# A change to a kernel

A Trainium2 kernel in Tile. Each change is traced through the code before it is run; then its result is given, and at the end why.

## The inputs

From the reference program:

~~~python
D_MODEL = 1024
BATCH = 1
SEQ = 512
DEPTH = 1
DEC_BATCH = 8
DEC_SEQ = 8
PAST_LEN = 1024
PAGE_SIZE = 128
N_DA_HEADS = 4
DA_DK = 64
DA_DV = 128
DA_WIDTH = N_DA_HEADS * DA_DV
QK_WIDTH = N_DA_HEADS * 2 * DA_DK
N_SG_GROUPS = 4
SG_CH = (D_MODEL - DA_WIDTH) // N_SG_GROUPS
SG_WIDTH = N_SG_GROUPS * SG_CH
CHUNK = 128
IN_WIDTH = 2 * QK_WIDTH + DA_WIDTH + 2 * SG_WIDTH
MIX_WIDTH = DA_WIDTH + SG_WIDTH
N_BUCKETS = 32
MAX_DISTANCE = 128
Q_BLOCK = 128
N_EXPERT_GROUPS = 4
EXPERTS_PER_GROUP = 4
N_EXPERTS = N_EXPERT_GROUPS * EXPERTS_PER_GROUP
TOP_K_IN_GROUP = 2
D_EXPERT = 512
N_MOD = 6
EPS = 1e-6
kernel_name = "hymba_diffattn_gmlp_hmoe_step"
_first_inputs = setup_inputs
_narrow_inputs = setup_inputs
~~~

The reference program's inputs, by name, type and shape:

~~~text
x_prompt: float32 [1, 512, 1024]
x_sample: float32 [8, 8, 1024]
c_prompt: float32 [1, 1024]
c_sample: float32 [8, 1024]
cache_k: float32 [80, 1, 128, 4, 128]
cache_v: float32 [80, 1, 128, 4, 128]
page_table: int32 [8, 8]
w_ada: float32 [1, 1024, 6144]
b_ada: float32 [1, 6144]
w_in: float32 [1, 1024, 2560]
w_o: float32 [1, 1024, 1024]
lam_q1: float32 [1, 64]
lam_k1: float32 [1, 64]
lam_q2: float32 [1, 64]
lam_k2: float32 [1, 64]
g_subln: float32 [1, 128]
rel_bias: float32 [32, 4]
g_sg_ln: float32 [1, 4, 128]
b_sg_ln: float32 [1, 4, 128]
w_s: float32 [1, 4, 128, 128]
b_s: float32 [1, 4, 128]
w_rg: float32 [1, 1024, 4]
b_rg: float32 [1, 4]
w_re: float32 [1, 1024, 16]
b_re: float32 [1, 16]
w_gate: float32 [1, 16, 1024, 512]
w_up: float32 [1, 16, 1024, 512]
w_down: float32 [1, 16, 512, 1024]
g_final: float32 [1024]
~~~

## The kernel

This version passes the check below. Parts that the changes do not touch are left out, as marked.

~~~python
import math
from contextlib import ExitStack
import numpy as np
import concourse.bass as bass
import concourse.tile as tile
from concourse import mybir
from concourse._compat import with_exitstack
F32 = mybir.dt.float32
F32R = mybir.dt.float32r
I32 = mybir.dt.int32
AF = mybir.ActivationFunctionType
ALU = mybir.AluOpType
AX = mybir.AxisListType
PSUM = bass.MemoryType.PSUM
DRAM = bass.MemoryType.DRAM
# ... lines 16 to 21 left out
W0P = 776
NBIG = 4
NMID = 6
NSMALL = NMID + 3
# ... lines 26 to 38 stand in the diff
    n = np.maximum(n, 0)
    nf = np.maximum(n, 1).astype(np.float32)
    large = MAX_EXACT + (np.log(nf / np.float32(MAX_EXACT)) / np.float32(np.log(128 / MAX_EXACT))
                         * np.float32(32 - MAX_EXACT)).astype(np.int32)
    large = np.minimum(large, 31)
    return np.where(n < MAX_EXACT, n, large)
class _Cols:
    def __init__(self):
        self.parts = []
        self.at = {}
        self.n = 0
    def add(self, name, a):
        a = np.asarray(a, np.float32)
        full = np.zeros((128, a.shape[1]), np.float32)
        full[:a.shape[0]] = a
        self.at[name] = (self.n, self.n + a.shape[1], a.shape[0])
        self.parts.append(full)
        self.n += a.shape[1]
def _constants():
# ... lines 58 to 73 left out
    c.add("pair", np.concatenate([row + 1, row + NTOK + 1], 1))
# ... lines 75 to 77 left out
    c.add("iota_e", np.tile(np.arange(16), (128, 1)))
# ... lines 79 to 102 left out
@with_exitstack
def step_kernel(ctx, tc, a, dbg=None):
    nc = tc.nc
    (x_prompt, x_sample, c_prompt, c_sample, cache_k, cache_v, page_table, w_ada, b_ada, w_in, w_o,
# ... lines 107 to 114 stand in the diff
    banks = ctx.enter_context(ExitStack())
    con = pool("con")
    dram = pool("dram", space=DRAM)
    def ring(p, n, tag):
# ... lines 119 to 128 left out
    vslot = ring(pool("rv", 3, first), 2048, "v")
# ... lines 130 to 141 left out
    def rows_of(row, n, parts=128):
        return bass.AP(tensor=row.tensor, offset=row.offset, ap=[[0, parts], [1, n]])
    blob = con.tile([128, _CONST.shape[1]], F32, name="blob")
    startt = vslot("startt")
    def C(name):
# ... lines 147 to 169 stand in the diff
        while live:
            ready = [done.get(s[1], math.inf) if not isinstance(s[1], float) else s[1] for s in live]
            n = next((n for n, t in enumerate(ready) if t <= clock), None)
            if n is None:
                clock = min(ready)
                assert clock < math.inf, [s[1] for s in live]
                continue
            try:
                wait = next(live[n][0])
                live[n][1] = clock + wait if isinstance(wait, (int, float)) else wait
# ... lines 180 to 192 left out
    for g in range(4):
        row = b_ada[0:1, g // 2 * 1024 + g % 2 * 128:]
        A.dma_start(bias0[32 * g:32 * g + 32],
                    bass.AP(tensor=row.tensor, offset=row.offset, ap=[[0, 32], [256, 4], [1, 128]]))
    ident, ones = C("ident"), C("ones")
    mhalf = con.tile([128, 8], F32, name="mhalf")
    G.memset(mhalf, -0.5)
    def rsqrt(src, parts, n, scale):
# ... lines 201 to 203 left out
        G.tensor_tensor(r[:parts, :n], t[:parts, :n], mhalf[:parts, :n], op=ALU.pow)
        return r[:parts, :n]
    def split(raw, h, l):
        A.copy(h, raw)
        return V.tensor_tensor(l, raw, h, op=ALU.subtract)
# ... lines 209 to 215 left out
    V.tensor_scalar(ce, ce, 1.0, None, op0=ALU.add)
# ... lines 217 to 219 left out
    def ada_rows(pm, n, tile_of):
        for k in range(8):
            for g in range(4):
                T.matmul(pm[32 * g:32 * g + 32, :n], cT[:, k, :], tile_of(k)[:, g * n:(g + 1) * n],
# ... lines 224 to 227 left out
    def ada_rest(j):
# ... lines 229 to 233 left out
        pm = bank("acc")
# ... lines 235 to 247 left out
        S.dma_start(m, bass.AP(tensor=row.tensor, offset=row.offset + 1024, ap=[[1024, 8], [0, 8], [1, 1024]])
                    if sample else rows_of(row, 1024))
# ... lines 250 to 254 left out
        A.activation(sq, xin[t], AF.Square, accum_out=ss)
        V.tensor_scalar(xin[t], xin[t], rsqrt(ss, 128, 1, 1.0 / D), None, op0=ALU.mult)
        for k2 in range(2):
# ... lines 258 to 276 left out
    def ada_first(q):
# ... lines 278 to 286 left out
        pm = bank("w")
        ada_rows(pm, 128, tile_of)
        ms = bias0[:, q]
        V.tensor_tensor(ms, pm[:, :128], ms, op=ALU.add)
# ... lines 291 to 297 left out
    def modulate(q):
# ... lines 299 to 307 left out
        G.tensor_tensor(h, h, scT[:, ks, 1:9, None].to_broadcast(sh4), op=ALU.mult)
        G.tensor_tensor(h, h, shT[:, ks, 1:9, None].to_broadcast(sh4), op=ALU.add)
        hv = h.rearrange("p k b q -> p k (b q)")
        A.copy(hs[:, ks, :64], hv)
        G.tensor_tensor(hs[:, ks, 64:], hv, hs[:, ks, :64], op=ALU.subtract)
    def mm3(out, x, w, first, last):
        T.matmul(out, x[0], w[0], start=first, stop=False)
        T.matmul(out, x[0], w[1], start=False, stop=False)
        T.matmul(out, x[1], w[0], start=False, stop=last)
    def mm2(out, x, w, first, last):
        T.matmul(out, x, w[0], start=first, stop=False)
# ... lines 319 to 322 left out
    G.memset(vsm[0][64:, :], 0.0)
# ... lines 324 to 326 left out
    def load_win(c, k2):
        raw = wpage("win")
        S.dma_start(raw.rearrange("p (k f) -> p k f", k=2),
                    w_in[0, k2 * 256:(k2 + 1) * 256, c * 512:(c + 1) * 512].rearrange("(k p) f -> p k f", p=128))
        return raw
    def weight_stream():
        todo = [(load_win, c, k2) for c in (4, 3) for k2 in range(4)] + [(load_wout, j) for j in range(8)]
        raw = [f(*x) for f, *x in todo[:2]]
        for n in range(len(todo)):
# ... lines 336 to 341 stand in the diff
    def z_steps(c, done, sample, load, ahead=None):
        acc = [bank("acc") for _ in range(4)]
        sb = bank("x")
        def prepare(k2):
            raw = load(c, k2)
# ... lines 347 to 349 left out
        if ahead is None:
            ws = [prepare(0)]
        for k2 in range(4):
            if ahead is not None:
                ws = ahead
                ws.append(next(load))
            elif k2:
                ws.append(prepare(k2))
            w = [[x[:, k * 512:(k + 1) * 512] for x in ws[-2 if ahead is not None else -1]] for k in range(2)]
            for k in (2 * k2, 2 * k2 + 1):
                for t in range(4):
                    cs = slice((k % 4) * 512 + t * 128, (k % 4) * 512 + (t + 1) * 128)
                    mm3(acc[t], (hh[k // 4][:, cs], hl[k // 4][:, cs]), w[k % 2], k == 0, k == 7)
                    if ahead is not None:
                        yield 0.0
            for k in (2 * k2, 2 * k2 + 1):
# ... lines 366 to 368 left out
        A.copy(lo[:64], sb[64:128, :])
        V.tensor_tensor(sample, sb[:64, :], lo[:64], op=ALU.add)
        for t in range(4):
            done(t, acc[t], A.copy if t % 2 else V.tensor_copy)
# ... lines 373 to 376 left out
    def z_heads(raw, h, scale, zTs):
        wh, wl = wpage("winh", F32R), wpage("winl", F32R)
        split(raw, wh, wl)
        pz, pzs = bank("acc"), bank("acc")
        for k in range(8):
            cs = slice((k % 4) * 512, (k % 4 + 1) * 512)
            wk = [x[:, k * 128:(k + 1) * 128] for x in (wh, wl)]
            T.matmul(pz, wk[0], hh[k // 4][:, cs], start=(k == 0), stop=False)
            T.matmul(pz, wk[0], hl[k // 4][:, cs], start=False, stop=False)
            T.matmul(pzs[:, :128], wk[0], hs[:, k], start=(k == 0), stop=False)
            T.matmul(pz, wk[1], hh[k // 4][:, cs], start=False, stop=(k == 7))
            T.matmul(pzs[:, :128], wk[1], hs[:, k], start=False, stop=(k == 7))
        z = half("zT")
        A.mul(z, pz, scale)
# ... lines 391 to 401 left out
    def attention_tables():
# ... lines 403 to 410 left out
        V.tensor_scalar(lam, lam, LAM_INIT, None, op0=ALU.add)
# ... lines 412 to 426 left out
        S.dma_start(hank, bass.AP(tensor=bwt.tensor, offset=bwt.offset + W0P, ap=[[1, 128], [WLEN, 4], [1, 256]]))
# ... lines 428 to 444 left out
        for j in range(2):
            pf = bank("w")
            T.matmul(pf, C("seld"), hdv[:, 4 * j:4 * j + 4, :], start=True, stop=True)
# ... lines 448 to 450 left out
        T.matmul(pf[:, :8], C("seld"), hdn, start=True, stop=True)
# ... lines 452 to 463 left out
    kvi = pd.tile([128, 8, 4], I32, name="kvi")
    def page_rows():
        pti = tiny([128, 8], "pti", I32, bufs=1)
        for i in range(8):
            pg_ = page_table[:, i:i + 1]
            S.dma_start(pti[16 * i:16 * i + 16], bass.AP(tensor=pg_.tensor, offset=pg_.offset, ap=[[0, 16], [8, 8]]))
        ptf = tiny([128, 8], "ptf", bufs=1)
        V.tensor_copy(ptf, pti)
        keep(V.scalar_tensor_tensor(kvi, ptf[:, :, None].to_broadcast([128, 8, 4]), 64.0,
                                    C("pid16")[:, None, :].to_broadcast([128, 8, 4]), op0=ALU.mult, op1=ALU.add))
    def gather(t, view, idx):
        G.indirect_dma_start(out=t, out_offset=None, in_=view,
                             in_offset=bass.IndirectOffsetOnAxis(ap=idx, axis=0))
        return t
    ck = cache_k.rearrange("n l (r h j) a d -> (n l r h) (j a d)", r=16, h=4)
    cv = cache_v.rearrange("n l (r h j) a d -> (n l r h) (j a d)", r=16, h=4)
    mxn = pd.tile([128, 8], F32, name="mxn")
    def decode_start():
# ... lines 482 to 490 left out
        V.reduce_max(mxn, snew, axis=AX.X)
# ... lines 492 to 498 left out
    def decode_all():
        kr, vr = ([[None] * 4 for _ in range(8)] for _ in range(2))
        def fetch(t, slot, view, b, ns):
# ... lines 502 to 508 stand in the diff
            for pair in range(2):
                for h in (2 * pair, 2 * pair + 1):
                    pk = bank("w")
                    for j in range(4):
                        T.transpose(pk[:, j * 128:(j + 1) * 128],
# ... lines 514 to 520 stand in the diff
                if h < 3:
                    keep(ins)
            yield 0.0
            V.tensor_tensor(P[:, hf * 512:(hf + 1) * 512], sp, biasD[:, hf * 512:(hf + 1) * 512], op=ALU.add)
            fetch(kr, kslot, ck, b + 1, (2 * hf, 2 * hf + 1))
            if hf == 0:
                fetch(vr, vslot, cv, b + 1, (0, 1))
        def softmax(b, P):
            Pn = tiny([128, 64], "Pn", bufs=2)
            mx = tiny([128, 1], "mxd")
            V.reduce_max(mx, P, axis=AX.X)
            V.tensor_scalar(mx, mx, mxn[:, b:b + 1], -1.0, op0=ALU.max, op1=ALU.mult)
            sm = tiny([128, 2], "smd")
            A.activation(P, P, AF.Exp, bias=mx, accum_out=sm[:, 0:1])
            A.activation(Pn, snew[:, b, :], AF.Exp, bias=mx, accum_out=sm[:, 1:2])
            st = tiny([128, 1], "std")
            V.tensor_tensor(st, sm[:, 0:1], sm[:, 1:2], op=ALU.add)
# ... lines 538 to 544 stand in the diff
            pa = bank("s")
            for j in range(8):
                T.matmul(pa[:, j * 32:(j + 1) * 32], P[:, j * 128:(j + 1) * 128], cb, start=True, stop=True)
            T.matmul(pa[:64, 256:288], Pn, cb, start=True, stop=True)
            aT = half("aTd")
            A.copy(aT[:, :256], pa[:, :256])
# ... lines 551 to 557 stand in the diff
                for h in range(4):
                    v = vr[b][j // 2][:, (j % 2) * 512 + h * 128:(j % 2) * 512 + (h + 1) * 128] if j < 8 else \
                        vsm[0][:, h * 128:(h + 1) * 128]
                    T.matmul(po[32 * h:32 * h + 32, :], aT[:, j * 32 + 8 * h:j * 32 + 8 * h + 32], v,
                             start=(j == 0), stop=(j == 8))
            fetch(vr, vslot, cv, b + 1, (2, 3))
            va = tiny([128, 1], "vad")
            A.activation(junk, po, AF.Square, accum_out=va)
# ... lines 566 to 572 stand in the diff
        fetch(kr, kslot, ck, 0, range(4))
        yield 0.0
        fetch(vr, vslot, cv, 0, range(4))
        before = None
        for b in range(8):
            P = page("Pd")
            yield from scores(b, 0, P)
            if before:
                yield from values(b - 1, *before)
            yield from scores(b, 1, P)
            before = softmax(b, P)
# ... lines 584 to 586 left out
        done["decoded"] = clock + 1.0
# ... lines 588 to 596 left out
    def prompt_scores(h, i, qT, kT):
        n = (i + 1) * 128
        near = min(n, 256)
        P = page("Pp").rearrange("p (m k) -> p m k", m=2)
# ... lines 601 to 604 left out
        for m in range(2):
            V.tensor_tensor(P[:, m, n - near:n], outs[m][:, n - near:n], biasP[:, h, 256 - near:], op=ALU.add)
            if n > near:
                A.activation(P[:, m, :n - near], outs[m][:, :n - near], AF.Identity, bias=far[:, h:h + 1])
        mx = tiny([128, 2], "mxp")
        V.reduce_max(mx, P[:, :, :n], axis=AX.X)
        V.tensor_scalar(mx, mx, -1.0, None, op0=ALU.mult)
        sm = tiny([128, 2], "smp")
        for m in range(2):
            A.activation(P[:, m, :n], P[:, m, :n], AF.Exp, bias=mx[:, m:m + 1], accum_out=sm[:, m:m + 1])
        V.reciprocal(sm, sm)
        V.tensor_tensor(sm[:, 1:2], sm[:, 1:2], nlam, op=ALU.mult)
        V.tensor_scalar(P[:, 0, :n], P[:, 0, :n], sm[:, 0:1], None, op0=ALU.mult)
        V.scalar_tensor_tensor(P[:, 0, :n], P[:, 1, :n], sm[:, 1:2], P[:, 0, :n], op0=ALU.mult, op1=ALU.add)
        return P
    def prompt_values(h, i, P, zv, o):
        n = (i + 1) * 128
        pa = bank("w")
        for j in range(i + 1):
            T.transpose(pa[:, j * 128:(j + 1) * 128], P[:, 0, j * 128:(j + 1) * 128], ident)
        aT = half("aTp")
        (A.copy if i % 2 else V.tensor_copy)(aT[:, :n], pa[:, :n])
# ... lines 627 to 630 left out
        A.copy(o[:, i, h * 128:(h + 1) * 128], po[:, :128])
# ... lines 632 to 651 left out
    def gate_tables():
# ... lines 653 to 670 left out
        T.matmul(pw[:64, :36], C("rep"), sgin, start=True, stop=True)
        V.tensor_copy(sgr, pw[:64, :36])
        for g in range(4):
            V.tensor_tensor(bd[:, g], sgr[:, 8 * g:8 * g + 8][:, None, :].to_broadcast([64, 8, 8]),
                            C("bm")[:, :, None].to_broadcast([64, 8, 8]), op=ALU.mult)
# ... lines 676 to 699 left out
    x1sd = dram.tile([64, 1024], F32, name="x1sd")
# ... lines 701 to 704 left out
    def router_tables():
        zero = half("zero")
        G.memset(zero, 0.0)
# ... lines 708 to 723 left out
    def mix_transposed(mg, m):
        for x in m:
            x.append(pslot("m", F32R))
        for k in range(4):
            pm = bank("acc")
# ... lines 729 to 735 stand in the diff
        return raw
    def z_cols(j, zT):
        return zT[j // 4][:, (j % 4) * 512:(j % 4 + 1) * 512]
    def residual(j, xs_, zT):
# ... lines 740 to 742 left out
        A.copy(z_cols(j, zT), px)
    def out_cols(j, w, m, zT):
        pz = bank("acc")
        for k in range(8):
            o = slice((k % 4) * 512, (k % 4 + 1) * 512)
            wk = [x[:, k * 128:(k + 1) * 128] for x in w]
            T.matmul(pz, wk[0], m[0][k // 4][:, o], start=(k == 0), stop=False)
            T.matmul(pz, wk[0], m[1][k // 4][:, o], start=False, stop=False)
            T.matmul(pz, wk[1], m[0][k // 4][:, o], start=False, stop=(k == 7))
            yield 0.0
        z = z_cols(j, zT)
        V.scalar_tensor_tensor(z, pz, modT[:, 0, j:j + 1], z, op0=ALU.mult, op1=ALU.add)
        sq = sqs[0] if j == 0 else half("sq2")
        A.activation(sq, z, AF.Square)
        if 0 < j < 7:
            V.tensor_tensor(sqs[0], sqs[0], sq, op=ALU.add)
        if j == 7:
            sqs.append(sq)
    def router_prompt():
# ... lines 762 to 764 left out
        V.reduce_sum(lg0, sh.rearrange("p k e -> p e k"), axis=AX.X)
# ... lines 766 to 768 left out
    def logits_half(k2, zT):
        pl = bank("s")
        for k in range(4):
            T.matmul(pl[32 * k:32 * k + 32, :], wk[:, 4 * k2 + k, :], zT[k2][:, k * 512:(k + 1) * 512],
                     start=True, stop=not (k2 and k % 3 == 0))
        if k2:
            for k, sq in ((0, sqs[0]), (3, sqs[1])):
                T.matmul(pl[32 * k:32 * k + 32, :], C("sumc"), sq, start=False, stop=True)
            V.tensor_tensor(lgT[0], pl, lgT[0], op=ALU.add)
        else:
            lgT.append(half("lgT"))
            V.tensor_copy(lgT[0], pl)
    def logits_prompt():
        pl = bank("x")
        for o in range(4):
            T.matmul(pl[:, 21 * o:21 * o + 21], lgT[0][:, o * 128:(o + 1) * 128], C("selg"), start=True, stop=True)
# ... lines 785 to 791 left out
    def norm_rows(o, r, x, zT, diag):
        for k2 in range(2):
            pm = bank("acc")
            for k in range(4):
                T.matmul(pm[:, k * 128:(k + 1) * 128], zT[k2][:, k * 512 + o * 128:k * 512 + (o + 1) * 128],
                         diag[:, (4 * k2 + k) * 128:(4 * k2 + k + 1) * 128], start=True, stop=True)
            A.activation(x.rearrange("t (k d) -> t d k", k=8)[:, k2 * 64:(k2 + 1) * 64, :],
                         pm.rearrange("t (d k) -> t d k", k=8), AF.Copy, scale=r[:, o:o + 1])
        G.dma_start(h2d[rows_at(o)[0], :], x, accum_op=ALU.add)
    def sum_rows(o, zT):
        for k2 in range(2):
            pm = bank("acc")
# ... lines 804 to 810 stand in the diff
        load_x(4, x)
        pm = bank("w")
        for k in range(4):
            T.transpose(pm[:, k * 64:(k + 1) * 64], mgs[:, k * 128:(k + 1) * 128], ident[:64, :64])
        A.copy(mT[:, :256], pm[:, :256])
        yield 1.0
        yield ("wo", 7)
        pz = bank("w")
        for k in range(8):
            for cc in range(2):
                T.matmul(pz[64 * cc:64 * cc + 64, :], osT[:, k, :] if k < 4 else mT[:, (k - 4) * 64:(k - 3) * 64],
                         wo[k][:, cc * 512:(cc + 1) * 512],
# ... lines 823 to 825 left out
        A.copy(hi[:64], pz[64:128, :])
        for cc, z in enumerate((pz[:64], hi[:64])):
            cs = slice(cc * 512, (cc + 1) * 512)
            tm = half("gm")
            keep(V.tensor_tensor(tm[:64], z, g1[:, cs], op=ALU.mult))
            V.tensor_tensor(x[:64, cs], x[:64, cs], tm[:64], op=ALU.add)
        rows, p = rows_at(4)
        S.dma_start(x1sd, x[:p])
# ... lines 834 to 843 left out
        for k2 in range(2):
            pm = bank("w")
            for k in range(4):
                kk = k2 * 4 + k
                T.transpose(pm[:, k * p:(k + 1) * p], hp[:p, kk * 128:(kk + 1) * 128], ident[:p, :p])
            A.copy(hT[:, k2 * 4:k2 * 4 + 4, :p], pm[:, :4 * p].rearrange("p (k t) -> p k t", k=4))
# ... lines 850 to 859 left out
    def route():
# ... lines 861 to 863 left out
        def first_max(v, rows, name):
            b4 = [128, 5, rows, 4]
            m, mm, eq = tl([rows], name + "m"), tl([rows], name + "x"), tl([rows, 4], name + "e")
            V.reduce_max(m, v, axis=AX.X)
            V.tensor_tensor(eq, v, m[:, :, :, None].to_broadcast(b4), op=ALU.is_equal)
            V.tensor_tensor(eq, eq, C("pri")[:, None, None, :].to_broadcast(b4), op=ALU.mult)
            V.reduce_max(mm, eq, axis=AX.X)
            V.tensor_tensor(eq, eq, mm[:, :, :, None].to_broadcast(b4), op=ALU.is_equal)
# ... lines 872 to 889 left out
        V.tensor_tensor(d2, d2, og, op=ALU.mult)
        V.reduce_sum(e2, d2, axis=AX.X)
        A.activation(e2, e2, AF.Exp)
        gp = tl([], "gp")
        V.reduce_sum(gp, d, axis=AX.X)
        V.reciprocal(gp, gp)
        rr = tl([], "rr")
        V.tensor_scalar(rr, e2, 1.0, None, op0=ALU.add)
# ... lines 898 to 901 left out
        V.tensor_tensor(wtl, wts, wth, op=ALU.subtract)
        yield
    s16 = [128, 16, 16]
    def st(shape, name, dt=F32):
# ... lines 906 to 912 stand in the diff
    idxt, idxd = ([con.tile([128, n], I32, name=f"{x}{i}") for i, n in enumerate(NCOL)] for x in ("idxt", "idxd"))
    rowf = [con.tile([128, 4, n], F32, name=f"rowf{i}") for i, n in enumerate(NCOL)]
    dup = con.tile([128, 4, NSMALL], F32, name="dup")
    idxs = con.tile([128, NSMALL], I32, name="idxs")
    FAR = 128.0 * NJOB
    def positions():
        pp = bank("x")[:, :96].rearrange("p (t e) -> p t e", e=16)
        T.matmul(pp, C("before"), M, start=True, stop=False)
# ... lines 921 to 923 left out
    def pair_rows(slot, ncol, ring):
        se = tiny([128, 2, 5, 16], "se", bufs=1)
        V.tensor_tensor(se, E, slot[:, None].to_broadcast([128, 2, 5, 16]), op=ALU.mult)
        slots, sjf, srf = (tiny([128, 2, 5], x, bufs=1) for x in ("slots", "sjf", "srf"))
        V.reduce_sum(slots, se, axis=AX.X)
        sj = tiny([128, 2, 5], "sj", I32, bufs=1)
        V.tensor_copy(sj, slots)
        V.tensor_scalar(sj, sj, 7, None, op0=ALU.logical_shift_right)
        V.tensor_copy(sjf, sj)
        V.scalar_tensor_tensor(srf, sjf, -128.0, slots, op0=ALU.mult, op1=ALU.add)
        n = 10 * ncol
        b4 = [128, 2, 5, ncol]
        cols = lambda x: x[:, :n].rearrange("p (j t n) -> p j t n", j=2, t=5)
        eq, op = cols(half("eq")), cols(half("op", F32R))
        V.tensor_tensor(eq, C("iota_j")[:, None, None, :ncol].to_broadcast(b4), sjf[:, :, :, None].to_broadcast(b4),
                        op=ALU.is_equal)
        V.tensor_tensor(op, eq, C("pair").rearrange("p (j t) -> p j t", j=2)[:, :, :, None].to_broadcast(b4),
                        op=ALU.mult)
        orows = []
        for t, k in ((1, 4), (0, 1)):
            orow = ring("orow", F32R).rearrange("p (j t r) -> p j t r", j=2, t=4)[:, :, :k]
            sh = [128, 2, k, 128]
            V.tensor_tensor(orow, C("iota_r")[:, None, None, :].to_broadcast(sh),
                            srf[:, :, t:t + k, None].to_broadcast(sh), op=ALU.is_equal)
            orows += [(orow[:p, j, m], j, t + m) for p in (128 if t else 64,) for m in range(k) for j in range(2)]
        pp = bank("x")
        def sums(out, values):
            for orow, j, t in orows:
                T.matmul(out, orow, values[:orow.shape[0], j, t], start=(t == 1 and j == 0), stop=(t == 0 and j == 1))
        sums(pp[:, :ncol], op)
        def weights(row):
            ow = half("ow", F32R)[:, :2 * n].rearrange("p (j t s n) -> p j t s n", j=2, t=5, s=2)
            for i, w in enumerate((wth, wtl)):
                V.tensor_tensor(ow[:, :, :, i, :], eq, w.rearrange("p t j -> p j t")[:, :, :, None].to_broadcast(b4),
                                op=ALU.mult)
            sums(pp[:, 128:128 + 2 * ncol], ow.rearrange("p j t s n -> p j t (s n)"))
            m = row.shape[1]
            V.tensor_copy(row, pp[:, 128:128 + m])
            V.tensor_tensor(row, pp[:, 128 + ncol:128 + ncol + m], row, op=ALU.add)
        return pp[:, :ncol], weights
    def write_lists(pair, i):
        n = NCOL[i]
        pair = pair[:, :n]
        pd1, pd2 = (tiny([128, 24], x, bufs=1)[:, :n] for x in ("pd1", "pd2"))
        V.tensor_scalar(pd1, pair, float(NTOK), -float(NTOK), op0=ALU.is_gt, op1=ALU.mult)
        V.scalar_tensor_tensor(pd1, pair, -1.0, pd1, op0=ALU.add, op1=ALU.add)
        V.tensor_scalar(idxt[i], pd1, 0.0, None, op0=ALU.max)
        V.tensor_scalar(pd2, pair, 0.0, C("trash"), op0=ALU.is_equal, op1=ALU.mult)
        V.tensor_tensor(rowf[i][:, 3], pd1, pd2, op=ALU.add)
        V.tensor_copy(idxd[i], rowf[i][:, 3])
        V.tensor_scalar(rowf[i][:, 1], pd1, 512.0, None, op0=ALU.is_ge)
        V.tensor_scalar(rowf[i][:, 2], pd1, 512.0, None, op0=ALU.is_lt)
    def order_experts():
        pos = positions()
        key = st([128, 16], "key")
# ... lines 979 to 984 stand in the diff
        V.tensor_scalar(big, rank, float(NBIG), 192.0, op0=ALU.is_lt, op1=ALU.mult)
        V.scalar_tensor_tensor(base, rank, float(NBIG), rank, op0=ALU.min, op1=ALU.add)
        V.tensor_tensor(cap, cap, capm, op=ALU.add)
        V.tensor_tensor(cap, cap, big, op=ALU.add)
        slot = tiny([128, 5, 16], "slot", bufs=1)
        s5 = [128, 5, 16]
# ... lines 991 to 1007 stand in the diff
            V.scalar_tensor_tensor(idxs[:, lo:hi], dup[:, 3, lo:hi], 128.0 / p, C("tile")[:, lo:hi],
                                   op0=ALU.mult, op1=ALU.add)
    def list_over():
        pos = tiny([128, 6, 16], "pos", bufs=1)
        V.tensor_copy(pos, positions())
        over = st([128, 16], "over")
        V.tensor_tensor(over, pos[:, 5, :], cap, op=ALU.subtract)
        nj, nj1 = st([128, 16], "nj"), st([128, 16], "nj1")
        V.tensor_scalar(nj, over, 0.0, None, op0=ALU.is_gt)
# ... lines 1017 to 1020 left out
        V.tensor_tensor(work16, C("iota_e")[:, None, :].to_broadcast(s16), C("iota_e")[:, :, None].to_broadcast(s16),
                        op=ALU.is_lt)
        V.tensor_tensor(work16, work16, nj[:, None, :].to_broadcast(s16), op=ALU.mult)
        ob = st([128, 16], "ob")
        V.reduce_sum(ob, work16, axis=AX.X)
        tot = st([128, 1], "tot")
        V.reduce_sum(tot, nj, axis=AX.X)
        V.tensor_copy(toti, tot)
        yield
        slot = tiny([128, 5, 16], "slot", bufs=1)
        s5 = [128, 5, 16]
        V.tensor_tensor(slot, pos[:, :5], cap[:, None, :].to_broadcast(s5), op=ALU.is_lt)
        V.scalar_tensor_tensor(slot, slot, FAR, pos[:, :5], op0=ALU.mult, op1=ALU.add)
        shift = st([128, 16], "shift")
        V.scalar_tensor_tensor(shift, ob, 128.0, cap, op0=ALU.mult, op1=ALU.subtract)
        V.tensor_tensor(slot, slot, shift[:, None, :].to_broadcast(s5), op=ALU.add)
        pair, weights = pair_rows(slot, NOVER, page)
        write_lists(pair, 1)
        yield
        weights(rowf[1][:, 0])
        yield
        oe = st([128, 16], "oe")
        V.tensor_tensor(oe, ob, nj, op=ALU.add)
        s24 = [128, NOVER, 16]
        ge, le2 = (half(x)[:, :NOVER * 16].rearrange("p (a b) -> p a b", a=NOVER) for x in ("ge", "le2"))
        ij = C("iota_j")[:, :NOVER, None].to_broadcast(s24)
# ... lines 1047 to 1049 left out
        V.tensor_tensor(ge, ge, le2, op=ALU.mult)
        V.tensor_tensor(ge, ge, C("iota_e")[:, None, :].to_broadcast(s24), op=ALU.mult)
        oeid = st([128, NOVER], "oeid")
        V.reduce_sum(oeid, ge, axis=AX.X)
        V.scalar_tensor_tensor(idxo, oeid[:, :, None].to_broadcast([128, NOVER, 2]), 256.0,
                               C("pid2")[:, None, :].to_broadcast([128, NOVER, 2]), op0=ALU.mult, op1=ALU.add)
    wgv = w_gate.rearrange("l e (p h k) f -> (l e p h) (k f)", p=128, h=2)
    wuv = w_up.rearrange("l e (p h k) f -> (l e p h) (k f)", p=128, h=2)
    wdv = w_down.rearrange("l e (p h k) f -> (l e p h) (k f)", p=128, h=2)
    raw_order = "vvvvv" + RING * 20
# ... lines 1060 to 1070 stand in the diff
        G.indirect_dma_start(out=xg[:p], out_offset=None, in_=h2d[:, :],
                             in_offset=bass.IndirectOffsetOnAxis(ap=idxt[0][:p, j:j + 1], axis=0))
        return xg
    def put(y, idx, parts=1):
        G.indirect_dma_start(out=x1d[:, :].rearrange("n (g c) -> (n g) c", g=parts), out_offset=bass.IndirectOffsetOnAxis(ap=idx, axis=0), in_=y, in_offset=None,
# ... lines 1076 to 1079 left out
            h, l = wpage("weh", F32R), wpage("wel", F32R)
            split(raw[:, q * 1024:(q + 1) * 1024], h, l)
            out.append((h, l))
        return out
# ... lines 1084 to 1092 stand in the diff
                for k in range(4):
                    kk = 4 * k2 + k
                    T.transpose(px[:, k * 128:(k + 1) * 128], xg[:, kk * 128:(kk + 1) * 128], ident)
# ... lines 1096 to 1101 stand in the diff
                yield
# ... lines 1103 to 1113 stand in the diff
            A.activation(sg, pz[0][b], AF.Silu)
            V.scalar_tensor_tensor(he.rearrange("t (k f) -> t f k", k=4), pz[1][b].rearrange("t (f k) -> t f k", k=4),
                                   rowf[0][:, 0, js[b]:js[b] + 1], sg.rearrange("t (f k) -> t f k", k=4),
                                   op0=ALU.mult, op1=ALU.mult)
# ... lines 1118 to 1123 left out
        for hf in range(2):
            yield
            w = halves(raws[r, 4 + hf])
            if hf == 0:
                py = [[bank("acc"), bank("acc")] for _ in range(n)]
            for k in range(2):
                kk = 2 * hf + k
                for b in range(n):
                    for cc in range(2):
                        mm3(py[b][cc], [es[b][:, o + kk * 128:o + (kk + 1) * 128] for o in (0, 512)],
                            [x[:, cc * 512:(cc + 1) * 512] for x in w[k]], kk == 0, kk == 3)
        ys = [page("y") for _ in range(n)]
        for b in range(n):
            g2 = g2p
            if b == 0:
                g2 = ys[b]
                A.activation(g2, g2p, AF.Identity, scale=rowf[0][:, 2, js[b]:js[b] + 1],
                             bias=rowf[0][:, 1, js[b]:js[b] + 1])
# ... lines 1142 to 1145 left out
        for b in range(n):
            put(ys[b], idxd[0][:, js[b]:js[b] + 1])
        yield
    def small_job(r, j):
# ... lines 1150 to 1152 left out
        xg = load_tokens(j, p)
        yield
        px = bank("w")
        for k in range(8):
            T.transpose(px[:, k * p:(k + 1) * p], xg[:p, k * 128:(k + 1) * 128], ident[:p, :p])
        xT = half("xT")
        A.copy(xT[:, :w], px[:, :w])
        for hf in range(2):
            yield
            if hf == 0:
                pz = bank("acc")
            for k in range(4):
                kk = 4 * hf + k
                for g in range(tiles):
                    up, c = divmod(g, tiles // 2)
                    T.matmul(pz[p * g:p * g + p, :w], xT[:, kk * p:(kk + 1) * p],
                             raws[r, 2 * up + hf][:, k * 512 + c * w:k * 512 + (c + 1) * w], start=(kk == 0), stop=(kk == 7))
        sg, he = half("sg"), half("he")
        A.activation(sg[64:128, :w], pz[0:64, :w], AF.Silu)
        V.scalar_tensor_tensor(he[:64, :w].rearrange("t (k f) -> t f k", k=4),
                               pz[64:128, :w].rearrange("t (f k) -> t f k", k=4), dup[64:128, 0, n:n + 1],
# ... lines 1174 to 1182 left out
        py = bank("acc")
# ... lines 1184 to 1189 left out
        A.activation(y, g2x[tiles], AF.Identity, scale=dup[:, 2, n:n + 1], bias=dup[:, 1, n:n + 1])
# ... lines 1191 to 1211 left out
    for _ in first_z:
# ... lines 1213 to 1224 left out
    for h in range(4):
# ... lines 1226 to 1241 left out
        if h == 2:
            ada_rest(3)
            G.memset(qbd, 0.0)
            page_rows()
            decoding = decode_all()
            next(decoding)
    router_prompt()
    first.close()
# ... lines 1250 to 1253 left out
    def bulk():
        nonlocal late, modt, diag, gf, g2p, g2s, x1s, g2x
        zvs = pslot("zvs").rearrange("p (t f) -> p t f", t=4)
        zu = pslot("zu").rearrange("p (t f) -> p t f", t=4)
        weights = weight_stream()
        ws = [next(weights)]
        yield from z_steps(4, lambda t, pz, ev: ev(zvs[:, t, :], pz), vsm[1], weights, ws)
        norms = [lambda t=t: lnorm(zvs[:, t, :], 128) for t in range(4)] + [lambda: lnorm(vsm[1], 64)]
        norms += [lambda t=t: subln(mgA[:, t, :], 128) for t in range(4)]
        for n, wait in enumerate(z_steps(3, lambda t, pz, ev: ev(zu[:, t, :], pz), mgs, weights, ws)):
            if n % 3 == 2 and norms:
                norms.pop(0)()
            yield wait
# ... lines 1267 to 1272 left out
        modt = ring(pool("mx", 5, late, side="right", reuse_waits="tile"), 1024, "m")
        sh2, diag = load_mod(modt("sh2"), "sh2", False), modt("diag")
        V.tensor_tensor(diag.rearrange("p (k f) -> p k f", k=8), ident[:, None, :].to_broadcast([128, 8, 128]),
                        modT[:, 2, :, None].to_broadcast([128, 8, 128]), op=ALU.mult)
        sqs.append(pool("sqs", 1, late, side="right").tile([128, 512], F32, name="sqs"))
        x1 = pslot("x1")
        xr.extend(load_x(o, x) for o, x in enumerate((x1[:, :1024], x1[:, 1024:], modt("x1"), modt("x1"))))
        hp = page("h2p")
        A.copy(hp.rearrange("t (k d) -> t d k", k=8), sh2.rearrange("t (d k) -> t d k", k=8))
        A.dma_start(h2d[0:512, :].rearrange("(o t) d -> t o d", o=4), hp[:, None, :].to_broadcast([128, 4, 1024]))
        yield from mix_transposed(zu, m)
        zT.extend([pslot("zT"), pslot("zT")])
        residual(0, xr, zT)
        for j in range(8):
            if j < 7:
                ws.append(next(weights))
                residual(j + 1, xr, zT)
            yield from out_cols(j, ws[8 + j], m, zT)
            if j == SPJ:
                logits_half(0, zT)
                yield 0.0
        e = [pslot("end") for _ in range(3)]
        gf, g2p, g2s, x1s = e[0][:, :1024], e[0][:, 1024:], e[1][:64, :1024], e[1][:64, 1024:]
        g2x = {2: e[2][:, :512], 4: e[2][:, 512:768]}
        S.dma_start(gf, rows_of(g_final, 1024))
        load_mod(g2p, "g2", False)
        load_mod(g2s, "g2", True)
        S.dma_start(x1s, x1sd)
        for n, x in g2x.items():
            for g in range(n):
                c, p = D // n, 128 // n
                S.dma_start(x[p * g:p * g + p], rows_of(modd[MOD["g2"], 0:1, g * c:(g + 1) * c], c, p))
        done["last"] = clock + 1.4
# ... lines 1306 to 1335 stand in the diff
        g1, sc2, sh2 = (load_mod(t(nm)[:64], nm, True) for nm, t in (("g1", page), ("sc2", page), ("sh2", modt)))
        yield from second_sample(wo, page("x1s"), g1, sc2, sh2)
        decode.close()
        vslot = ring(pool("rv", 5, rv), 2048, "v")
        act0 = ring(pool("ra0", 2, rv, reuse_waits="tile"), 1024, "a")
        done["sampled"] = clock
    big = [(r, (n,)) for r in range(NBIG) for n in range(6)]
    small = [(r, ns) for r in range(NBIG, NBIG + NSMALL) for ns in ((0, 2), (1, 3), (4, 5))]
    plan, used, keys = [], [], {}
    at = len(big) + len(small)
    for i in range(at):
        n = at - LAST
        m = FIRST * 6 // FB
        late_big = (i + 1 - m) * (6 * NBIG - 6) // (n - m) > (i - m) * (6 * NBIG - 6) // (n - m)
        r, ns = (big if (i % FIRST < FB if i < m else i < n and late_big) else small).pop(0)
        keys.setdefault(r, []).append(i)
        new = [(r, n) for n in ns if r > 0 or n >= AHEAD]
# ... lines 1353 to 1361 stand in the diff
            if nm in dbg:
                S.dma_start(dbg[nm], t_)
    events = []
    def add(key, fn):
        events.append((key, len(events), fn))
    def add_job(gen, keys):
        step = lambda: next(gen)
# ... lines 1369 to 1371 left out
            add(k, step)
        add(keys[-1] + 1.6, step)
    for q, ks in keys.items():
        add_job(big_job(q, (2 * q, 2 * q + 1)) if q < NBIG else small_job(q, q + NBIG), ks)
# ... lines 1376 to 1383 stand in the diff
        while events and events[-1][0] < key:
            events.pop()[2]()
    late.close()
    open_banks(acc=6, w=2)
# ... lines 1388 to 1392 left out
    lp = ctx.enter_context(tc.tile_pool(name="loop", bufs=1, reuse_waits="tile"))
    nover = nc.values_load(toti[0:1, 0:1], min_val=0, max_val=NOVER)
    with tc.For_i(0, nover, 1) as i:
        io = lp.tile([128, 4], I32, name="io")
        V.tensor_copy(io[:, 0:2], idxo[:, bass.ds(i, 1), :].rearrange("p a h -> p (a h)"))
        V.tensor_copy(io[:, 2:3], idxt[1][:, bass.ds(i, 1)])
        V.tensor_copy(io[:, 3:4], idxd[1][:, bass.ds(i, 1)])
        fo = lp.tile([128, 3], F32, name="fo")
        V.tensor_copy(fo[:, :, None], rowf[1][:, 0:3, bass.ds(i, 1)])
        xg = lp.tile([128, 1024], F32, name="lxg")
        G.indirect_dma_start(out=xg, out_offset=None, in_=h2d[:, :],
                             in_offset=bass.IndirectOffsetOnAxis(ap=io[:, 2:3], axis=0))
        lxT = lp.tile([128, 1024], F32, name="lxT")
        for k2 in range(2):
            px = bank("w")
            for k in range(4):
                kk = 4 * k2 + k
                T.transpose(px[:, k * 128:(k + 1) * 128], xg[:, kk * 128:(kk + 1) * 128], ident)
            A.copy(lxT[:, k2 * 512:(k2 + 1) * 512], px)
        def stream(view, hf):
            return gather(lp.tile([128, 2048], F32, name="lraw", bufs=2), view, io[:, hf:hf + 1])
        pz = []
        for view in (wgv, wuv):
            pz.append(bank("acc"))
            for hf in range(2):
                raw = stream(view, hf)
                for k in range(4):
                    kk = 4 * hf + k
                    T.matmul(pz[-1], lxT[:, kk * 128:(kk + 1) * 128], raw[:, k * 512:(k + 1) * 512],
                             start=(kk == 0), stop=(kk == 7))
        sg = lp.tile([128, 512], F32, name="lsg")
        A.activation(sg, pz[0], AF.Silu)
        he = xg[:, :512]
        V.scalar_tensor_tensor(he.rearrange("t (k f) -> t f k", k=4), pz[1].rearrange("t (f k) -> t f k", k=4),
# ... lines 1427 to 1431 left out
        py = [bank("ms"), bank("ms")]
        for hf in range(2):
            raw = stream(wdv, hf)
            for k in range(2):
                kk = 2 * hf + k
                for cc in range(2):
                    T.matmul(py[cc], sg[:, kk * 128:(kk + 1) * 128],
                             raw[:, k * 1024 + cc * 512:k * 1024 + cc * 512 + 512],
                             start=(kk == 0), stop=(kk == 3))
        A.activation(lxT, g2p, AF.Identity, scale=fo[:, 2:3], bias=fo[:, 1:2])
# ... lines 1442 to 1455 left out
        A.activation(y, x, AF.Square, accum_out=s3[:p])
# ... lines 1457 to 1476 left out
def kernel(**inputs):
# ... lines 1478 to 1480 left out
    arrays, args = {}, []
    given = [(name, np.ascontiguousarray(inputs[name])) for name in _INS]
    given += [("consts", _CONST), ("start", _START)]
    for name, a in given:
        arrays[f"in_{name}_dram"] = a
        args.append(nc.dram_tensor(f"in_{name}_dram", a.shape, mybir.dt.from_np(a.dtype), kind="ExternalInput").ap())
    for i, (shape, dtype) in enumerate(_OUTS):
        dt = mybir.dt.from_np(np.dtype(dtype))
        args.append(nc.dram_tensor(f"out_{i}_dram", shape, dt, kind="ExternalOutput").ap())
# ... lines 1490 to 1493 left out
~~~

## The check

Each version is built for the chip and then run in the instruction-level simulator with its race detector on. The run must end, and the outputs must be finite and agree with the reference within bounds. A version can fail by a data race, a semaphore race, a deadlock, NaN or inf, wrong values, a read of memory that it has not written, or a refusal by the build. The simulator fills memory that was never written with NaN and refuses most reads of bytes that still belong to an earlier tile. Tile gives a tile its slot at its first write; tiles of one tag take their slots in the order in which the code first writes them, while other ready work may be reordered; a deadlock over slots is found when the kernel is built.

## Change 1, to the kernel above

~~~diff
--- before.py
+++ after.py
@@ -26,13 +26,13 @@
 NSTAT = 2 * NBIG + NSMALL
 NOVER = 24
 NJOB = NSTAT + NOVER
-AHEAD = 5
+AHEAD = 6
 FIRST = 5
 FB = 2
 SPJ = 6
 TK = 7.4
 RING = 'pvpvpvpvv'
-HURRY = 1
+EARLY = 2
 LAST = 6
 MAX_EXACT = 16
 def _bucket(n):
@@ -107,8 +107,18 @@
      lam_q1, lam_k1, lam_q2, lam_k2, g_subln, rel_bias, g_sg_ln, b_sg_ln, w_s, b_s, w_rg, b_rg,
      w_re, b_re, w_gate, w_up, w_down, g_final, consts, start,
      y_prompt, y_sample, nk_prompt, nv_prompt, nk_sample, nv_sample, nsgv_sample) = a
-    V, A, G, S = nc.vector, nc.scalar, nc.gpsimd, nc.sync
     keep = tc.keep_in_program_order
+    pins = {"pe": False, "all": False}
+    class InOrder:
+        def __init__(self, engine):
+            self.engine = engine
+        def __getattr__(self, name):
+            op = getattr(self.engine, name)
+            def call(*args, **kw):
+                ins = op(*args, **kw)
+                return keep(ins) if pins["all"] and ins is not None else ins
+            return call
+    V, A, G, S = (InOrder(e) for e in (nc.vector, nc.scalar, nc.gpsimd, nc.sync))
     def pool(name, bufs=1, stack=ctx, **kw):
         return stack.enter_context(tc.tile_pool(name=name, bufs=bufs, **kw))
     front, early, decode, first = (ctx.enter_context(ExitStack()) for _ in range(4))
@@ -147,23 +157,21 @@
         table, at = (startt, _AT_START) if name in _AT_START else (blob, _AT)
         lo, hi, rows = at[name]
         return table[:rows, lo:hi]
-    clock, loaded, done, pinned = 0.0, 0.0, {}, False
+    clock, loaded, done = 0.0, 0.0, {}
     def on_pe(op, out, a, *rest, **kw):
         nonlocal clock
         rows, n = out.shape[0], math.prod(out.shape[1:])
         clock += max(n, 32) / 2400 * (1 if a.dtype == F32R else 4 * min(rows, 128) / 128 if rows in (32, 64) else 4 if op is
                                       nc.tensor.matmul else 2)
         ins = op(out, a, *rest, **kw)
-        if pinned:
-            keep(ins)
-        return ins
+        return keep(ins) if pins["pe"] else ins
     class T:
         matmul = staticmethod(lambda *a, **kw: on_pe(nc.tensor.matmul, *a, **kw))
         transpose = staticmethod(lambda *a, **kw: on_pe(nc.tensor.transpose, *a, **kw))
     def arrival(us):
         nonlocal loaded
         loaded = max(loaded, clock) + us
-        return loaded + 2.0
+        return loaded + 3.0
     def in_turn(*streams):
         nonlocal clock
         live = [[g, 0.0] for g in streams]
@@ -336,6 +344,7 @@
             wh, wl = wpage("winh", F32R), wpage("winl", F32R)
             keep(split(raw[n], wh, wl))
             if n + 2 < len(todo):
+                arrival(1.75)
                 f, *x = todo[n + 2]
                 raw.append(f(*x))
             yield wh, wl
@@ -502,7 +511,7 @@
             if b < 8:
                 for n in ns:
                     t[b][n] = gather(slot("kvraw"), view, kvi[:, b, n:n + 1])
-                    done["kv", b, n, view is cv] = arrival(1.46)
+                    done["kv", b, n, view is cv] = arrival(1.75)
         def scores(b, hf, P):
             yield ("kv", b, 2 * hf + 1, False)
             kts = []
@@ -514,7 +523,7 @@
                                     kr[b][2 * hf + j // 2][:, (j % 2) * 512 + h * 128:(j % 2) * 512 + (h + 1) * 128], ident)
                     kts.append(half("ktr"))
                     (V.tensor_copy if h % 2 else A.copy)(kts[-1], pk)
-                yield 1.1
+                yield 1.8
             sp = bank("s")
             for h in (3, 2, 0, 1):
                 ins = T.matmul(sp[32 * h:32 * h + 32, :], qbd[:, b, h, :], kts[h], start=True, stop=True)
@@ -538,7 +547,7 @@
             V.reciprocal(st, st)
             cb = tiny([128, 32], "cbd", bufs=2)
             V.tensor_scalar(cb, C("cmask"), st, cfac, op0=ALU.mult, op1=ALU.mult)
-            done["P", b] = clock + 5.5
+            done["P", b] = clock + 7.0
             return P, Pn, cb
         def values(b, P, Pn, cb):
             yield ("P", b)
@@ -551,7 +560,7 @@
             V.tensor_copy(aT[:64, 256:288], pa[:64, 256:288])
             G.memset(aT[64:128, 256:288], 0.0)
             G.memset(aT[:, 288:312], 0.0)
-            yield 0.9
+            yield 1.6
             yield ("kv", b, 3, True)
             po = bank("s")[:, :128]
             for j in range(9):
@@ -566,7 +575,7 @@
             rs = rsqrt(va, 128, 1, 1.0 / 128)
             on = half("ond")[:, :128]
             V.scalar_tensor_tensor(on, po, rs, gsub, op0=ALU.mult, op1=ALU.mult)
-            yield 2.9
+            yield 4.5
             pt = bank("s")[:, :128]
             T.transpose(pt, on, ident)
             V.tensor_copy(osT[:, :, 8 * b:8 * b + 8], pt.rearrange("p (h x) -> p h x", h=4)[:, :, :8])
@@ -729,7 +738,7 @@
             for t in range(4):
                 T.transpose(pm[:, t * 128:(t + 1) * 128], mg[:, t, k * 128:(k + 1) * 128], ident)
             split(pm, *(x[-1][:, k * 512:(k + 1) * 512] for x in m))
-            yield 0.0
+            yield 0.4
     def load_wout(j):
         raw = wpage("wo")
         S.dma_start(raw.rearrange("p (k f) -> p k f", k=8), w_o[0, :, j * 128:(j + 1) * 128].rearrange("(k p) f -> p k f", p=128))
@@ -804,7 +813,7 @@
             for k in range(4):
                 T.transpose(pm[:, k * 128:(k + 1) * 128], zT[k2][:, k * 512 + o * 128:k * 512 + (o + 1) * 128], ident)
             x1 = half("x1")
-            (V.tensor_copy if k2 else A.copy)(x1, pm)
+            A.copy(x1, pm)
             S.dma_start(x1d[rows_at(o)[0], k2 * 512:(k2 + 1) * 512], x1)
     def second_sample(wo, x, g1, sc2, sh2):
         mT = half("msT")
@@ -906,7 +915,8 @@
         return mid.tile(shape, dt, name=name)
     work16 = mid.tile(s16, F32, name="work16")
     rank, base, cap = (st([128, 16], n) for n in ("rank", "base", "cap"))
-    eidi = [con.tile([128, 16], I32, name="eidi") for _ in range(2)]
+    eidi = con.tile([128, 16], I32, name="eidi")
+    eid0 = con.tile([128, 1], I32, name="eid0")
     idxo = con.tile([128, NOVER, 2], I32, name="idxo")
     toti = con.tile([128, 1], I32, name="toti")
     NCOL = (NSTAT, NOVER)
@@ -979,6 +989,10 @@
         V.scalar_tensor_tensor(key, pos[:, 5, :], 16.0, C("rev_e"), op0=ALU.mult, op1=ALU.add)
         V.tensor_tensor(work16, key[:, None, :].to_broadcast(s16), key[:, :, None].to_broadcast(s16), op=ALU.is_gt)
         V.reduce_sum(rank, work16, axis=AX.X)
+        first = st([128, 17], "first")
+        V.scalar_tensor_tensor(first[:, :16], rank, 0.0, C("iota_e"), op0=ALU.is_equal, op1=ALU.mult)
+        V.reduce_sum(first[:, 16:], first[:, :16], axis=AX.X)
+        V.tensor_copy(eid0, first[:, 16:])
         big, capm = st([128, 16], "big"), st([128, 16], "capm")
         V.tensor_scalar(cap, rank, float(NBIG + NSMALL), 32.0, op0=ALU.is_lt, op1=ALU.mult)
         V.tensor_scalar(capm, rank, float(NBIG + NMID), 32.0, op0=ALU.is_lt, op1=ALU.mult)
@@ -991,17 +1005,16 @@
         V.tensor_tensor(slot, pos[:, :5], cap[:, None, :].to_broadcast(s5), op=ALU.is_ge)
         V.scalar_tensor_tensor(slot, slot, FAR, pos[:, :5], op0=ALU.mult, op1=ALU.add)
         V.scalar_tensor_tensor(slot, base[:, None, :].to_broadcast(s5), 128.0, slot, op0=ALU.mult, op1=ALU.add)
+        yield
+        pair, weights = pair_rows(slot, NSTAT + NSTAT % 2, modt)
+        write_lists(pair, 0)
+        yield
         V.tensor_tensor(work16, rank[:, None, :].to_broadcast(s16), C("iota_e")[:, :, None].to_broadcast(s16),
                         op=ALU.is_equal)
         V.tensor_tensor(work16, work16, C("iota_e")[:, None, :].to_broadcast(s16), op=ALU.mult)
-        eid = st([128, 16], "eid")
-        V.reduce_sum(eid, work16, axis=AX.X)
-        V.tensor_copy(eidi[0], eid)
-        yield 4.0
-        pair, weights = pair_rows(slot, NSTAT + NSTAT % 2, modt)
-        write_lists(pair, 0)
+        V.reduce_sum(first[:, :16], work16, axis=AX.X)
+        V.tensor_copy(eidi, first[:, :16])
         weights(rowf[0][:, 0])
-        V.tensor_copy(eidi[1], eid)
         for p, lo, hi in ((64, 0, NMID), (32, NMID, NSMALL)):
             for g in range(0, 128, p):
                 V.tensor_copy(dup[g:g + p, :, lo:hi], rowf[0][:p, :, 2 * NBIG + lo:2 * NBIG + hi])
@@ -1060,11 +1073,10 @@
     raws, experts = {}, {}
     def load_half(r, n):
         slot = {"p": pslot, "v": vslot}[raw_order[len(raws)]]
-        late_ = -1 if len(raws) < AHEAD else len(raws) - AHEAD >= HURRY
-        if (r, late_) not in experts:
-            experts[r, late_] = nc.values_load(eidi[max(late_, 0)][0:1, r:r + 1], engines=[mybir.EngineType.SP], min_val=0, max_val=15)
+        if r not in experts:
+            experts[r] = nc.values_load(eidi[0:1, r:r + 1] if r else eid0[0:1], engines=[mybir.EngineType.SP], min_val=0, max_val=15)
         raws[r, n] = slot("wraw")
-        w = (w_gate, w_up, w_down)[n // 2][0, bass.ds(experts[r, late_], 1)].rearrange("e (p h k) f -> (e p) h (k f)", p=128, h=2)
+        w = (w_gate, w_up, w_down)[n // 2][0, bass.ds(experts[r], 1)].rearrange("e (p h k) f -> (e p) h (k f)", p=128, h=2)
         S.dma_start(raws[r, n], w[:, n % 2])
     def load_tokens(j, p):
         xg = page("xg")
@@ -1084,9 +1096,9 @@
     def big_job(r, js):
         n = len(js)
         xs2 = []
-        xgs = [load_tokens(j, 128) for j in js]
-        yield
-        for xg in xgs:
+        xgs = [load_tokens(j, 128) for j in js] if r else xg0
+        yield
+        def tokens(xg):
             xh, xl = act1("xh", F32R), act1("xl", F32R)
             for k2 in range(2):
                 px = bank("w")
@@ -1096,6 +1108,8 @@
                 o = slice(k2 * 512, (k2 + 1) * 512)
                 split(px, xh[:, o], xl[:, o])
             xs2.append((xh, xl))
+        for xg in xgs[:n if r else 1]:
+            tokens(xg)
         pz = [[], []]
         for j in range(2):
             for hf in range(2):
@@ -1103,11 +1117,16 @@
                 w = halves(raws[r, 2 * j + hf])
                 if hf == 0:
                     pz[j] = [bank("acc") for _ in range(n)]
-                for k in range(4):
+                start_ = r + j + hf == 0
+                for k, b in [(k, b) for b in range(n) for k in range(4)] if start_ else \
+                        [(k, b) for k in range(4) for b in range(n)]:
                     kk = 4 * hf + k
-                    for b in range(n):
-                        mm3(pz[j][b], [x[:, kk * 128:(kk + 1) * 128] for x in xs2[b]],
-                            [x[:, (k % 2) * 512:(k % 2 + 1) * 512] for x in w[k // 2]], kk == 0, kk == 7)
+                    if b == len(xs2):
+                        tokens(xgs[b])
+                    mm3(pz[j][b], [x[:, kk * 128:(kk + 1) * 128] for x in xs2[b]],
+                        [x[:, (k % 2) * 512:(k % 2 + 1) * 512] for x in w[k // 2]], kk == 0, kk == 7)
+                if start_:
+                    pins["pe"] = pins["all"] = False
         es = []
         for b in range(n):
             sg, he = half("sg"), half("he")
@@ -1306,30 +1325,32 @@
     def load_wo(k, slot):
         wo.append(slot("wo"))
         S.dma_start(wo[k], w_o[0, k * 128:(k + 1) * 128, :])
-        done["wo", k] = arrival(1.46)
+        done["wo", k] = arrival(1.75)
     def prompt_chain():
         yield "last"
+        yield "sampled"
+        pins["all"] = True
         logits_half(1, zT)
-        yield 1.0
         r = logits_prompt()
-        yield 0.0
-        yield "sampled"
         routing = route()
         next(routing)
         for o in range(2):
             norm_rows(o, r, xr[o], zT, diag)
         lists = order_experts()
-        wait = next(lists)
-        for rn in [(0, n) for n in range(AHEAD)] + plan[:HURRY]:
-            load_half(*rn)
+        next(lists)
+        for n in range(EARLY):
+            load_half(0, n)
         for o in range(2, 4):
             norm_rows(o, r, xr[o], zT, diag)
+        next(lists)
+        xg0.extend(load_tokens(j, 128) for j in range(2))
         next(routing)
-        yield wait
         for _ in lists:
             pass
         for o in range(4):
             sum_rows(o, zT)
+        for n in range(EARLY, AHEAD):
+            load_half(0, n)
     def sample_chain():
         nonlocal vslot, act0
         yield "decoded"
@@ -1353,9 +1374,10 @@
         plan += new
         used += [i] * len(new)
     late = modt = diag = act0 = gf = g2p = g2s = x1s = g2x = None
-    zT, xr, wo, lgT, sqs = [], [], [], [], []
+    zT, xr, wo, lgT, sqs, xg0 = [], [], [], [], [], []
     rv = ctx.enter_context(ExitStack())
     open_banks(acc=4, w=2, s=1, x=1)
+    pins["pe"] = True
     in_turn(sample_chain(), prompt_chain(), decoding, bulk())
     if dbg is not None:
         for nm, t_ in (("L", L), ("idxt", idxt[1]), ("idxo", idxo), ("toti", toti)):
@@ -1376,8 +1398,8 @@
     more = list_over()
     for n in range(6):
         add(at / 2 + 2 * n, lambda: next(more, None))
-    for i, rn in enumerate(plan[HURRY:]):
-        add(used[max(i + HURRY - 10, 0)] - 0.3, lambda rn=rn: load_half(*rn))
+    for i, rn in enumerate(plan):
+        add(used[max(i - 10, 0)] - 0.3, lambda rn=rn: load_half(*rn))
     events.sort()
     events.reverse()
     def until(key):
~~~

### Trace

1. The diff in order:
- AHEAD 5→6; HURRY is replaced by EARLY=2.
- `InOrder` wraps V, A, G and S; `pins["pe"]` guards TensorE.
- `pinned` goes, `arrival` returns a later time, and several yields change. These act on the emission clock only.
- `sum_rows` copies on ScalarE alone.
- `eidi` becomes one tile; `eid0` [128,1] I32 is new.
- `order_experts` gains `first` [128,17] and has its yields and its expert-id block moved.
- `load_half` keys registers by `r`.
- `big_job` takes `xg0` for r=0, delays the second token transpose, and clears the pins.
- `prompt_chain` is reordered.
- `plan` is now consumed without HURRY.

2. New names first. `eid0` is written by `V.tensor_copy(eid0, first[:, 16:])`. `first[:, :16]` comes from `rank == 0` times `iota_e`, and its sum goes to column 16. The operands are [128,16] in SBUF, and the reduce writes a disjoint column. `key` is count·16 plus a per-expert term named `rev_e`, so the rank is meant to be a permutation and exactly one expert has rank 0. That gives its id, the same value as the sum over `work16` for r=0. The only readers are `load_half(0, n)` calls after `next(lists)`. The write comes first, so this closes.

3. Could `eidi` be read before its write? For r>0 the read is `eidi[0:1, r:r+1]`, reached only through `plan`. `new` keeps `r > 0 or n >= AHEAD`; with AHEAD=6 no r=0 half remains, as n stops at 5. The plan loads are events after `in_turn`, and `eidi` is written inside `for _ in lists`. `first[:, :16]` is overwritten there after its reduce, on tracked tiles. Closed.

4. `order_experts` has two yields. The first `next(lists)` runs through `slot`, the last reader of `pos` in bank "x". The second runs `pair_rows` and `write_lists(pair, 0)`, which writes `idxt[0]` and `idxd[0]`. Then `load_tokens(0)` and `load_tokens(1)` read `idxt[0]`. `next(routing)` finishes `wth` and `wtl`, and the tail calls `weights(rowf[0][:, 0])`, which reads them. The order holds.

5. Is the pair bank lost between the two calls? `pp = bank("x")` has one buffer and is written by `sums`, then again at columns 128 onward in `weights`. Between them come token gathers and the routing tail, whose printed lines touch no PSUM bank. NSTAT is 2·4+9=17, padded to 18, so the weights take columns 128..163 of 512. The first group ends before the second starts, and no sum is open. `eq` stays live in a half tile; no printed line between takes enough halves to need it back.

6. Does `xg0` read a complete h2d? The prompt rows are prefilled by the A DMA in `bulk`, before `done["last"]`. `norm_rows` for o=0..3 accumulates before the gather is emitted. The sample rows come from `second_sample`, ahead of "sampled". The Trainium skill says that two DMAs on one engine are not ordered and that a completion wait is needed; Tile adds that wait from its DRAM dependence on `h2d`. `sum_rows` writes x1d, which the gather does not read.

7. `big_job` with r=0, n=2. Step one takes `xgs = xg0`. Step two transposes xg 0, so `len(xs2)=1`. At j=0, hf=0, `start_` is true and the list is b=0,k=0..3, then b=1,k=0..3. At b=1,k=0, `b == len(xs2)`, so `tokens(xgs[1])` runs, giving length 2; at k=1 it does not repeat. Each b has its own acc bank and starts at kk=0. The accumulation in bank 0 is partial while transposes write a "w" bank, a different bank, so the has_written bits are not cleared. At hf=1 and j=1 the old order returns with `xs2` full. For r>0, `xgs[:2]` transposes both at once. Values are the same as before.

8. Slots after AHEAD=6. Loads 0..4 are v, load 5 is p and holds (0,5), used at key 11 because r=0 has keys 0,1,5,6,10,11. Load 6 (v) is (4,0), load 7 (p) is (4,2), both at key 2; 8 (v) and 9 (p) at key 3; 10 (v) and 11 (p) at key 4. Load 12 and 13 (v) are needed at 7, load 14 (p) at 8. Suspicion: does load 14 wait for load 5 until key 11? Slots come from a free pool, so load 14 may take load 7's slot, free after key 2. For v: load 6 takes (0,0)'s, 8 takes (0,1)'s, 10 takes load 6's after key 2, 12 takes 8's after key 3, 13 takes 10's after key 4, 15 takes (0,2)'s after key 5. Each release precedes the need. A middle load keeps the old distance: plan[i] is load 6+i, emitted at the use of load i-4, ten back, as 5+i against i-5 before.

9. Can load 5 find a p slot while pinned? It is emitted after all `norm_rows` and `sum_rows`, the readers of `zT` and `x1`. Its predecessors on SP are the x1d stores and loads 0..4, none of which needs a later instruction. The three "end" tiles stay held, as before. The p count is in left-out lines, but the demand on it comes later than before.

10. Does pinning close a cycle? `pins["all"]` turns on after "last" and "sampled", when bulk, decode and the sample chain have ended. In that window emission is sequential: every tile reused there has its readers emitted earlier. Loads ahead of their slot's readers begin at `used[0]-0.3` = 1.7; the pins clear in job 0's hf=0 step at key 0. The first-step key offsets are in left-out lines. TensorE alone is pinned during decode, where `fetch` of b+1 is emitted before `values(b-1)` reads its tiles. That fetch sits on unpinned G, and the PE reads of b-1 precede PE reads of b+1, so nothing turns back.

11. In `on_pe`, `return keep(ins)` needs keep to return the instruction, because `scores` then calls `keep(ins)` on the result. No printed line contradicts this. Queue and memory choices are unchanged: `sum_rows` on ScalarE reads fp32 PSUM and writes SBUF. Growth is 68 bytes in mid, and con grows slightly by `eid0`.

12. Weighing: no certain fault appears. The riskiest access is the early gather into `xg0`, closed by `write_lists(pair, 0)` and the four `norm_rows` emitted before it. The residual risk is a slot cycle through the pinned order in left-out ring sizes. The forecast is a pass.

Verdict before the run: it passes the check (chance of passing: 75 in 100).

### Result

The version produced NaN or inf.

~~~text
NonfiniteError: x1sd_275 has 65536 nan elements, 100%
~~~

## Trying a fix

The message names the DRAM tile `x1sd`, [64, 1024]: 65536 elements, all of it NaN, so it was read with nothing in it. Its write, `S.dma_start(x1sd, x[:p])`, is emitted by `second_sample`, after "decoded". Its printed read, `S.dma_start(x1s, x1sd)`, is emitted at the end of `bulk`, which waits for neither "decoded" nor "sampled". Only the emission clock kept the write first. The change raises the waits in `scores` and `values` and `done["P", b]`, by up to 6.6 for each b, and `weight_stream` adds `arrival(1.75)` 14 times, delaying key and value arrivals; `mix_transposed` gains only 1.6 a call. Emitted first, the read has no earlier write to depend on. The repair must order the read by "sampled". `prompt_chain` has by then passed "last" too, so `x1s` exists; `sample_chain` could come too early for that.

~~~diff
--- before.py
+++ after.py
@@ -1317,5 +1317,4 @@
         load_mod(g2p, "g2", False)
         load_mod(g2s, "g2", True)
-        S.dma_start(x1s, x1sd)
         for n, x in g2x.items():
             for g in range(n):
@@ -1330,4 +1329,5 @@
         yield "last"
         yield "sampled"
+        S.dma_start(x1s, x1sd)
         pins["all"] = True
         logits_half(1, zT)
~~~

The load of `x1s` is now emitted after the write of `x1sd` whatever the clock does, so Tile sees the dependence and waits. The slot of `e[1]` is still taken by the first write, `load_mod(g2s, "g2", True)`, and no space changes. The load sits before the pins and the expert loads on SP and needs only earlier work. What remains is a second fault that the early stop hid, in the early gather or the pinned order; the build itself went through. Chance of passing: 85 in 100.

The patched version passed the check.

The pass confirms that emitting the `x1s` load after "sampled" is enough, and no second fault showed. It does not show which raised wait tipped the order, and the patched version was not run on a chip. That `bulk` waits for neither "decoded" nor "sampled" was read from its printed lines alone; lines 1267 to 1272 of it are left out. The patch cures the fault. It keeps all of the change, and gives up only the load's early place in `bulk`. A `yield "sampled"` before the load in `bulk` would also order it, but would hold back `done["last"]`.

## Why change 1 failed

Tile takes dependences from the order of emission. A load emitted before the store has no producer, and the store merely becomes a later overwrite. `in_turn` emits whichever stream is ready on a modelled clock, so the waits decide that order. Before the change, the shorter waits must have happened to put the store first, since no printed named wait did. This is inferred from the earlier pass; the clock's values are not printed. By the code, a chip would be harmed too: the load would fetch whatever DRAM held into `x1s`, the sample residual (not run).

The trace in hindsight. Step 1 went wrong first: the yields "act on the emission clock only". It treated that clock as harmless, but here the clock decides program order between streams, and so which access Tile sees as the producer. No step visited `S.dma_start(x1s, x1sd)`.

Step 6 checked `h2d` across streams and relied on "sampled". That guard stands in `prompt_chain`; no printed line of `bulk` has it, and the patched version moves the load behind it. Step 10 noted that both streams have ended before `pins["all"]` turns on, but never asked which ended first. Listing tiles written in one stream and read in another, with the `done` key between them, would have shown a tile with no printed key. Summing the longer decode waits would have shown its margin shrinking.

Step 11's "68 bytes" counts the new `first` but not the removed `eid` of 64 bytes, so the net in mid is 4 bytes before padding. Step 12 then took a slot cycle for the residual risk, while the order of store and load across two streams was left unchecked.

To carry over. When a change alters waits in a clock-driven emitter of several streams, list every tile, DRAM included, that one stream writes and another reads, and require that something other than the modelled clock, such as a named wait, has the writer emitted first.
